# A change to a kernel

A Trainium2 kernel in raw Bass. Each change is traced through the code before it is run; then its result is given, and at the end why.

## The inputs

From the reference program:

~~~python
D_MODEL = 1024
BATCH = 1
SEQ = 256
DEPTH = 1
DEC_BATCH = 1
DEC_SEQ = 1024
PAST_LEN = 512
GRID_W = 64
HEAD_DIM = 64
ATTN_HEADS = 8
ATTN_KV_HEADS = 2
ATTN_GROUP = ATTN_HEADS // ATTN_KV_HEADS
ATTN_Q_W = ATTN_HEADS * HEAD_DIM
ATTN_KV_W = ATTN_KV_HEADS * HEAD_DIM
Q_BLOCK = 128
ROPE_THETA = 10000.0
DN_HEADS = 8
DN_DK = 64
DN_DV = 64
DN_K_W = DN_HEADS * DN_DK
DN_V_W = DN_HEADS * DN_DV
DN_DIRS = 2
CONV_W = 3
CONV_CH = 2 * DN_K_W + DN_V_W
CHUNK = 64
N_GROUPS = 4
EXPERTS_PER_GROUP = 4
N_EXPERTS = N_GROUPS * EXPERTS_PER_GROUP
TOP_K_IN_GROUP = 2
D_FF_EXPERT = 256
N_MOD = 6
EPS = 1e-6
IN_SPLITS = (ATTN_Q_W, ATTN_KV_W, ATTN_KV_W, DN_K_W, DN_K_W, DN_V_W,
             DN_DIRS * DN_HEADS, DN_DIRS * DN_HEADS, DN_V_W, D_MODEL, D_MODEL)
IN_W = ATTN_Q_W + 2 * ATTN_KV_W + 2 * DN_K_W + 2 * DN_V_W + 2 * DN_DIRS * DN_HEADS + 2 * D_MODEL
kernel_name = 'hybrid_flow_gqa_deltanet_hmoe_step'
~~~

The reference program's inputs, by name, type and shape:

~~~text
x_prompt: float32 [1, 256, 1024]
x_sample: float32 [1, 1024, 1024]
c: float32 [1, 1024]
cache_attn_k: float32 [1, 1, 2, 512, 64]
cache_attn_v: float32 [1, 1, 2, 512, 64]
state_delta: float32 [1, 1, 2, 8, 64, 64]
c_ctx: float32 [1024]
w_mod: float32 [1, 1024, 6144]
b_mod: float32 [1, 6144]
norm_mix: float32 [1, 1024]
norm_ffn: float32 [1, 1024]
norm_final: float32 [1024]
w_in: float32 [1, 1024, 4896]
q_norm: float32 [1, 64]
k_norm: float32 [1, 64]
conv_w: float32 [1, 3, 1536]
a_log: float32 [1, 2, 8]
dt_bias: float32 [1, 2, 8]
dn_norm: float32 [1, 64]
w_attn_br: float32 [1, 512, 1024]
w_dn_br: float32 [1, 512, 1024]
w_out: float32 [1, 1024, 1024]
w_rg: float32 [1, 1024, 4]
b_rg: float32 [1, 4]
w_re: float32 [1, 1024, 16]
b_re: float32 [1, 16]
w_gate_e: float32 [1, 16, 1024, 256]
w_up_e: float32 [1, 16, 1024, 256]
w_down_e: float32 [1, 16, 256, 1024]
~~~

## The kernel

This version passes the check below. Parts that the changes do not touch are left out, as marked.

~~~python
from contextlib import ExitStack
import itertools
import numpy as np
import concourse.bass as bass
from concourse import mybir
F32 = mybir.dt.float32
I32 = mybir.dt.int32
U32 = mybir.dt.uint32
ALU = mybir.AluOpType
ACT = mybir.ActivationFunctionType
AX = mybir.AxisListType
P = 128
D = 1024
KD = D // P
CTX, LAT, PAST = 256, 1024, 512
T = CTX + LAT
# ... lines 17 to 54 left out
    before = (part[:, None] < free[None, :]).astype(np.float32)
# ... lines 56 to 72 left out
def build(nc, a, outs):
    ctx = ExitStack()
    with ctx:
# ... lines 76 to 87 left out
        rows_d = nc.dram_tensor("row_scratch", [8 * KD, P], F32).ap()
# ... lines 89 to 97 left out
        ident, same_head, ones = take(P), take(P), take(P)
# ... lines 99 to 101 left out
        eye_st, neg_eye, rot, before, block_dir = take(C), take(C), take(P), take(P), take(2)
# ... lines 103 to 112 left out
        norm_mix, norm_ffn = prm[:, 64:72], prm[:, 72:80]
# ... lines 114 to 116 left out
        mod = sb("mod", [P, 48, 2])
        A1 = sb("A1", [P, KD, 2])
        A2 = sb("A2", [P, KD, 2])
# ... lines 120 to 122 left out
        stat = sb("stat", [P, 64])
# ... lines 124 to 129 left out
        R = sb("R", [P, KD * T + 12288 + 8704 + 12 * T])
        RB = KD * T
        R0, R4, R1, R3 = R[:, 0:RB], R[:, RB:RB + 12288], R[:, RB + 12288:RB + 20992], R[:, RB + 20992:RB + 20992 + 12 * T]
# ... lines 133 to 137 left out
        ps = ctx.enter_context(nc.psum_tensor("ps", [P, 8, 512], F32))
        block = ctx.enter_context(nc.Block())
        names = """cond_in params_in consts_in act_once  dve_once wmod_used mod_row mod_turned ss_ready rstdx_ready
          xn_ready xt_done xt_used mod_ready ht_dve ht_act w_used vw_in vba_used past_in pe_once gemm gemm_used conv_ready
          sigm_ready z_ready sq_ready ssq root_ready rot_mm rot_used y_ready tile_done   sp_out
# ... lines 143 to 148 left out
          rows_turned rows_in out_mm out_used h2_ready rout_mm rout_used
               pool_dma   ew_ready hst_mm hst_used gu_mm
          gu_sig hid_ready hidt_mm hidt_used dn_mm ysb_ready out_ready  dve_chain
          act_chain pool_chain arrivals""".split()
        rings = dict(tu_in=3, wmod_in=4, x_in=6, w_in=NW, mw_in=2, ew_in=RING_E, hs_in=2, y_in=8, h2_out=2, y_out=2)
        names += [f"{n}{i}" for n, k in rings.items() for i in range(k)]
        S = {n: sem(n) for n in names}
        counts = {n: 0 for n in names}
        def count(name):
            counts[name] += 1
            return counts[name]
# ... lines 160 to 164 left out
        EARLY, NMOD = 4, 12
        wmod_sb = [r.rearrange("p (k n) -> p k n", k=KD) for r in (R1[:, 0:4096], R1[:, 4096:8192], R3[:, 8192:12288], R4[:, 7424:11520])]
        wmod_late = R4[:, 7424:11520].rearrange("p (k n) -> p k n", k=KD)
        mod_row = sb("mod_row", [P, 2, P])
        def mod_strip(j):
            return wmod_sb[j] if j < EARLY else wmod_late
        w_sb = [R4[:, i * 1024:(i + 1) * 1024].rearrange("p (k n) -> p k n", k=KD) for i in range(NW)]
# ... lines 172 to 177 stand in the diff
            return 3 * n + g + (NT if n >= NA else 0)
        x_v = [a["x_prompt"][0].rearrange("(n p) d -> n p d", p=P), a["x_sample"][0].rearrange("(n p) d -> n p d", p=P)]
        def x_tile(n):
            return x_v[0][n] if n < 2 else x_v[1][n - 2]
        prm_rows = R4[:, 11520:11648]
        NX = 6
        xs = [R3[:, i * D:(i + 1) * D] for i in range(NX)]
        xn = [R3[:, (NX + i) * D:(NX + 1 + i) * D] for i in range(2)]
        junk = R3[:, 12288:12288 + D]
# ... lines 187 to 189 left out
        def scratch(n):
            base, r = (6144, R3) if n < NA else (0, R1)
# ... lines 192 to 197 left out
        cos_t, sin_t = R3[:, 1536:2560], R3[:, 2560:3584]
        dT = R3[:, :].rearrange("p (a t) -> p a t", a=12)
# ... lines 200 to 202 left out
                return qT[:, i, :]
            if kind == "ak":
                return kT[:, 0:T]
            return dT[:, {"dq": 0, "dk": 4, "dv": 8}[kind] + i, :]
# ... lines 207 to 213 stand in the diff
        diag = [R3[:, 13312 + g * 512:13312 + (g + 1) * 512].rearrange("p (a c) -> p a c", a=4) for g in range(2)]
        ast = R3[:, 14336:14336 + 64]
        sums = [ast[:, i * 8:(i + 1) * 8].rearrange("p (g a) -> p g a", g=2) for i in range(2)]
        inv_sum = ast[:, 16:24].rearrange("p (g a) -> p g a", g=2)
# ... lines 218 to 285 left out
        odT = R3[:, 0:4 * T].rearrange("p (a t) -> p a t", a=4)
        mT = R3[:, 4 * T:12 * T].rearrange("p (k t) -> p k t", k=KD)
# ... lines 288 to 298 left out
        row_pack, pack_turned = R4[:, 11648:11712], R4[0:64, 11712:11840]
# ... lines 300 to 305 left out
        gt = R3[:, 14400:14720].rearrange("p (n c) -> p n c", n=NT)
        zt = R3[:, 14720:15040].rearrange("p (n c) -> p n c", n=NT)
        zero_f = R3[:, 14400:14400 + 16 * PLANE // P]
        one_c, eps_head, eps_unit = epsc[:, 0:1], epsc[:, 2:3], epsc[:, 3:4]
        h2 = [R3[:, i * D:(i + 1) * D] for i in range(2)]
        h2T = [R3[:, (2 + i) * D:(3 + i) * D].rearrange("p (k t) -> p k t", k=KD) for i in range(2)]
        rw = R3[:, 4096:4096 + 160].rearrange("p (k n) -> p k n", k=KD)
        lg = R3[:, 4352:4352 + 200].rearrange("p (n c) -> p n c", n=NT)
        rs = R3[:, 4608:4608 + 3000]
        EW = 6144
        ew = [R[:, RB + o:RB + o + EW] for o in RING_AT]
        hs = [R3[:, 8192 + i * D:8192 + (i + 1) * D] for i in range(2)]
        hsT = [R3[:, 6144 + i * D:7168 + i * D].rearrange("p (k t) -> p k t", k=KD) for i in range(2)]
        hid = [R3[:, 10240 + i * 256:10240 + (i + 1) * 256] for i in range(2)]
        sgh = [R3[:, 10752 + i * 256:10752 + (i + 1) * 256] for i in range(2)]
        hidT = [R3[:, 11264 + i * 256:11264 + (i + 1) * 256].rearrange("p (k t) -> p k t", k=2) for i in range(2)]
        y_sb = [R3[:, 12032 + i * D:12032 + (i + 1) * D] for i in range(2)]
        rat = [4608]
        def rsc(*shape):
            n = int(np.prod(shape))
            rat[0] += n
            r = R3[:, rat[0] - n:rat[0]]
# ... lines 328 to 344 left out
        r_lane = R3[:, 11520:11520 + 2 * NT * P].rearrange("p (j c) -> p j c", c=P)
# ... lines 346 to 350 left out
        nf_row = R3[:, 14080:14080 + 1024]
# ... lines 352 to 360 left out
        def _(sp):
            def mod_load(j):
                sp.dma_start(mod_strip(j), w_mod_v[:, :, j * 512:(j + 1) * 512]).then_inc(S[f"wmod_in{j if j < EARLY else 0}"], 16)
# ... lines 364 to 388 left out
            for n in range(NA):
# ... lines 390 to 392 left out
            sp.wait_ge(S["wmod_used"], EARLY)
            mod_load(EARLY)
# ... lines 395 to 399 left out
                sp.dma_start(v_sb[:, NT:14, g * HD:(g + 1) * HD], a["cache_attn_v"][0, 0, g].rearrange("(n p) d -> p n d", p=P)).then_inc(S["past_in"], 16)
            for j in range(EARLY + 1, NMOD):
                sp.wait_ge(S["wmod_used"], j)
                mod_load(j)
# ... lines 404 to 416 stand in the diff
                strip(n)
            sp.wait_ge(S["dve_once"], 5)
            for h in range(2):
                for cp in range(2):
# ... lines 421 to 426 stand in the diff
            sp.sem_inc(S["arrivals"], 1)
            sp.wait_ge(S["arrivals"], 5 * 2)
            for n in range(NA + NW, len(TILES)):
                strip(n)
# ... lines 431 to 433 left out
            def inverses_back(b):
# ... lines 435 to 438 left out
                for x, src in enumerate((b_t, b_u)):
                    sp.dma_start(blocks_of(tu_d, 4 * x + 2 * (b % 2)), src).then_inc(S["tu_out"], 16)
# ... lines 441 to 456 left out
            for b in range(NCK // 2):
# ... lines 458 to 468 left out
                if b == CTX_CH:
                    sp.wait_ge(S["s_ready"], PAIRS * CTX_CH)
                    for d in range(2):
                        for h in range(2):
                            sp.dma_start(outs[4][0, 0, d].rearrange("(a h) k v -> h k a v", h=2)[h], S_ctx[h * HD:(h + 1) * HD, 4 * d:4 * d + 4, :]).then_inc(S["sp_out"], 16)
            sp.wait_ge(S["sp_out"], 272)
# ... lines 475 to 480 left out
            def rows_load(dst, first, n):
                src = bass.AP(rows_d.tensor, first * D, [[0, P], [1, n * D]])
                sp.dma_start(dst, src).then_inc(S["rows_in"], 16)
# ... lines 484 to 497 left out
            sp.dma_start(R4[:, 10240:12288].rearrange("p (k n) -> p k n", k=2), w_out_v[:, 0:2]).then_inc(S["rows_in"], 16)
            sp.dma_start(ow[2], w_out_v[:, 2]).then_inc(S["rows_in"], 16)
            sp.wait_ge(S["rows_in"], 64)
# ... lines 501 to 508 left out
            def x2_store(n):
                sp.wait_ge(S["out_used"], n + 1)
                sp.dma_start(sums_of(n), x2[:, n, :]).then_inc(S["sp_out"], 16)
# ... lines 512 to 517 left out
            sp.dma_start(rw[:, :, 0:4], a["w_rg"][0].rearrange("(k p) n -> p k n", p=P)).then_inc(S["rows_in"], 16)
            sp.dma_start(rw[:, :, 4:20], a["w_re"][0].rearrange("(k p) n -> p k n", p=P)).then_inc(S["rows_in"], 16)
            sp.wait_ge(S["rows_in"], 112)
# ... lines 521 to 525 left out
            def expert_load(e):
                b = ew[e % RING_E]
                for half, name in enumerate(("w_gate_e", "w_up_e")):
# ... lines 529 to 534 left out
            sp.dma_start(nf_row, a["norm_final"].unsqueeze(0).broadcast_to([P, D])).then_inc(S["rows_in"], 16)
# ... lines 536 to 558 left out
            for n in range(NT):
                sp.wait_ge(S["out_ready"], n + 1)
                sp.dma_start(y_out_v[0][n] if n < 2 else y_out_v[1][n - 2], x2[:, n, :]).then_inc(S["sp_out"], 16)
            sp.wait_ge(S["sp_out"], 272 + 32 * NT)
        @block.tensor
        def _(pe):
            mm = nc.tensor.matmul
            turn128 = nc.tensor.transpose
            def mod_rows(j, bank):
                if j < EARLY:
                    pe.wait_ge(S[f"wmod_in{j}"], 16)
                else:
                    pe.wait_ge(S["wmod_in0"], 16 * (j - EARLY + 2))
                if j - 1 > 0:
                    pe.wait_ge(S["mod_row"], 4 * (j - 1))
                for k in range(KD):
                    for q in range(4):
                        last = mm(ps[32 * q:32 * q + 2, bank, 0:P], cond_s[:, k, :], mod_strip(j)[:, k, q * P:(q + 1) * P],
                                  start=(k == 0), stop=(k == KD - 1))
                last.then_inc(S["wmod_used"], 1)
            def mod_turn(j, bank, col):
                pe.wait_ge(S["mod_row"], 4 * (j + 1))
                o = col + 8 * j
                mm(ps[:, bank, o:o + 8].rearrange("p (q c) -> p q c", q=4), mod_row[:, j % 2, :], ident.rearrange("p (q r) -> p q r", q=4)[:, :, 0:2],
                   start=True, stop=True).then_inc(S["mod_turned"], 1)
            def x_turned(n):
                pe.wait_ge(S["xn_ready"], n + 1)
                for h in range(2):
# ... lines 587 to 589 left out
                    for k in range(4):
                        last = turn128(ps[:, 1 + u % 4, k * P:(k + 1) * P], xn[n % 2][:, (4 * h + k) * P:(4 * h + k + 1) * P], ident)
                    last.then_inc(S["xt_done"], 1)
            pe.wait_ge(S["consts_in"], 32)
            for n in range(NX):
                x_turned(n)
                if n == 1:
                    pe.wait_ge(S["cond_in"], 16 * 14)
                    turn128(ps[:, 0, 0:P], prm_rows, ident).then_inc(S["mod_turned"], 1)
            pe.wait_ge(S["dve_once"], 2)
            mod_rows(0, 5)
            mod_rows(1, 6)
            for n in range(NX, NT):
                x_turned(n)
            for j in range(2, EARLY + 2):
                mod_turn(j - 2, 0, 0)
                if j < EARLY:
                    mod_rows(j, 5 + j % 2)
            def late_mod(j):
                if j - 1 >= EARLY:
                    mod_turn(j - 1, 7, P)
                if j < NMOD:
                    mod_rows(j, 7)
            def ring_free(u):
                if u - 3 > 0:
                    pe.wait_ge(S["gemm_used"], u - 3)
                if u - 3 - 3 * NA > 0:
                    pe.wait_ge(S["vba_used"], min(u - 3 - 3 * NA, NT))
            halves = [slice(0, C), slice(C, 2 * C)]
            def decays(n, bank):
                for d in range(2):
                    mm(ps[:, bank, 256 * d:256 * d + 256], after_bd[:, d, :], flat(gme[n % 2][:, 4 * d:4 * d + 4, :]), start=True, stop=True)
                mm(ps[:, bank + 1, :], same_head, flat(gme[n % 2]), start=True, stop=True).then_inc(S["decay_mm"], 1)
            def grams(n, bank):
                pe.wait_ge(S["e_ready"], PAIRS * (n + 1))
                pe.wait_ge(S["gr_ready"], n + 1)
                for a in range(PAIRS):
                    p, cols = a % 4, chunk_cols(n, a // 4)
                    for lo in halves:
                        last = mm(ps[lo, bank + a // 4, p * P:(p + 1) * P].rearrange("p (x c) -> p x c", x=2), dT[lo, 4 + p, cols],
                                  dT[lo, p:p + 5:4, cols], start=True, stop=True)
                last.then_inc(S["gram_mm"], 1)
            def gemm(n):
                pe.wait_ge(S[f"w_in{n % NW}"], strips_in(n))
                for g, (c0, w) in enumerate(GROUPS):
                    u = group(n, g)
                    ring_free(u)
                    for k in range(KD):
# ... lines 638 to 641 left out
                        last = mm(ps[:, u % 4, 0:w], w_sb[n % NW][:, k, :], hT[:, k, c0:c0 + w],
# ... lines 643 to 656 left out
            def ssq(n):
# ... lines 658 to 662 left out
                if 2 * min(n, NA) > 0:
                    pe.wait_ge(S["rot_used"], 2 * min(n, NA))
                for g, (c0, w) in enumerate(GROUPS):
                    mm(ps[:, 4 + g, 0:w], same_head, scratch(n)[1][:, c0:c0 + w], start=True, stop=True).then_inc(S["ssq"], 1)
            def rotate(n):
                pe.wait_ge(S["y_ready"], n + 1)
                for g in (1, 2):
                    c0, w = GROUPS[g]
                    mm(ps[:, 4 + g, 0:w], rot, out_of(n)[:, c0:c0 + w], start=True, stop=True).then_inc(S["rot_mm"], 1)
            def tiles(first, end):
                for n in range(first, end + 2):
                    if n < end:
                        gemm(n)
                    if first <= n - 2 < NA:
# ... lines 677 to 679 left out
            def values_betas(n):
                u = 3 * NA + n
                ring_free(u)
                for k in range(KD):
                    last = mm(ps[:, u % 4, 0:160], hT[:, k, n * P:(n + 1) * P], vw[:, k, :], start=(k == 0), stop=(k == KD - 1))
                last.then_inc(S["gemm"], 1)
            for n in range(NA):
                gemm(n)
                late_mod(EARLY + n)
                if n == 2:
                    pe.wait_ge(S["past_in"], 96)
                if n >= 2:
                    rotate(n - 2)
                if n >= 1:
                    ssq(n - 1)
# ... lines 695 to 705 stand in the diff
            pe.wait_ge(S["vba_used"], NT)
# ... lines 707 to 718 stand in the diff
            pe.wait_ge(S["arrivals"], 5 * 1)
            def scores(i, some):
                qt, h4 = QH[i]
                c0 = keys(qt)[0]
                for j, w in some:
# ... lines 724 to 726 left out
                    for g in range(2):
                        lo = slice(g * HD, (g + 1) * HD)
                        last = mm(ps[:, 2 * (u % 2) + g, 0:w], qT[lo, h4, qt * P:(qt + 1) * P], kT[lo, c0 + j * 512:c0 + j * 512 + w],
# ... lines 730 to 739 left out
            def turn(i, g):
                pe.wait_ge(S["p_ready"], 2 * i + g + 1)
                for j, w in slices(i):
                    v = TURN0[i, g] + j
                    bank_free(v)
                    for k in range(w // P):
                        last = turn128(ps[:, 4 + v % 3, k * P:(k + 1) * P], s_sb[i % 2][g][:, j * 512 + k * P:j * 512 + (k + 1) * P], ident)
                    last.then_inc(S["pt_mm"], 1)
            def values(i):
# ... lines 749 to 755 left out
                for j in range(nk):
                    for g in range(2):
                        lo = slice(g * HD, (g + 1) * HD)
                        last = mm(ps[lo, 7, (i % 4) * P:(i % 4 + 1) * P], v_sb[:, v0 + j, lo], pT[i % 2][g][:, j, :],
                                  start=(j == 0), stop=(j == nk - 1))
                last.then_inc(S["pv_mm"], 1)
            def spread(qt):
# ... lines 763 to 765 left out
                for g in range(2):
                    lo = slice(g * HD, (g + 1) * HD)
                    last = mm(ps[lo, 4 + v % 3, :], ones[:, 0:HD], diag[g].rearrange("p a c -> p (a c)"), start=True, stop=True)
# ... lines 769 to 785 left out
            tiles(NA, len(TILES))
# ... lines 787 to 790 left out
            def product(bank, lhs, rhs, start=True, stop=True, alone=True):
                for a in range(PAIRS):
                    for lo in halves:
                        last = mm(ps[lo, bank, a * C:(a + 1) * C], lhs(a)[lo], rhs(a)[lo], start=start and (alone or a == 0), stop=stop and (alone or a == PAIRS - 1))
# ... lines 795 to 852 left out
            def out_ssq(n):
# ... lines 854 to 856 left out
                for g, (c0, w) in enumerate(GROUPS):
                    mm(ps[:, 4 + g, 0:w], same_head, osq[n % 2][:, c0:c0 + w], start=True, stop=True).then_inc(S["ossq_mm"], 1)
            out_ssq(0)
            pe.wait_ge(S["once_in"], 16)
            for n in range(4):
                for g, (c0, w) in enumerate(GROUPS):
# ... lines 863 to 865 left out
                    for k in range(KD):
                        last = mm(ps[:, u % 4, 0:w], dgw[:, k, n * P:(n + 1) * P], hT[:, k, c0:c0 + w], start=(k == 0), stop=(k == KD - 1))
# ... lines 868 to 874 left out
            for u, (c, g) in enumerate(MU):
# ... lines 876 to 883 left out
                for x in range(2):
                    for k in range(KD):
                        mm(ps[:, o + x, 0:w], wk[:, x, k, :], hT[:, k, c0:c0 + w], start=(k == 0), stop=(k == KD - 1))
                    for k in range(4):
                        last = mm(ps[:, o + 2 + x, 0:w], wb[:, x, k, :], (aoT, odT)[x][:, k, c0:c0 + w], start=(k == 0), stop=(k == 3))
# ... lines 889 to 895 left out
            pe.wait_ge(S["rows_in"], 64)
# ... lines 897 to 906 left out
            def h2_turned(n):
                pe.wait_ge(S["h2_ready"], n + 1)
                for h in range(2):
# ... lines 910 to 912 left out
                    for k in range(4):
                        last = turn128(ps[:, 4 + u % 2, k * P:(k + 1) * P], h2[n % 2][:, (4 * h + k) * P:(4 * h + k + 1) * P], ident)
                    last.then_inc(S["hst_mm"], 1)
            def router(n):
                if n == 0:
                    pe.wait_ge(S["rows_in"], 112)
# ... lines 919 to 921 left out
                for k in range(KD):
                    last = mm(ps[:, 6 + n % 2, 0:20], h2T[n % 2][:, k, :], rw[:, k, :], start=(k == 0), stop=(k == KD - 1))
# ... lines 924 to 934 left out
            mm(ps[:, 4, 0:(NT + 1) * NE], before, flat(m_all), start=True, stop=False)
            for n in range(NT):
                last = mm(ps[:, 4, (n + 1) * NE:(NT + 1) * NE].rearrange("p (n e) -> p n e", e=NE), ones,
# ... lines 938 to 940 left out
            for j in range(2 * NT):
                last = mm(ps[:, 5, 0:MT], r_lane[:, j, :], r_hot[:, j, :], start=(j == 0), stop=(j == 2 * NT - 1))
            last.then_inc(S["pe_once"], 1)
            for j in range(2 * NT):
                last = mm(ps[:, 4, 256:256 + MT], r_lane[:, j, :], r_hot_w[:, j, :], start=(j == 0), stop=(j == 2 * NT - 1))
            last.then_inc(S["pe_once"], 1)
            pe.wait_ge(S["dve_once"], 9)
            def turn_slots(t):
                pe.wait_ge(S[f"hs_in{t % 2}"], landed(t, 2))
                for h in range(2):
                    if 2 * t - 1 + h > 0:
                        pe.wait_ge(S["hst_used"], 2 * NT + 2 * t - 1 + h)
                    for k in range(4):
                        last = turn128(ps[:, h, k * P:(k + 1) * P], hs[t % 2][:, (4 * h + k) * P:(4 * h + k + 1) * P], ident)
                    last.then_inc(S["hst_mm"], 1)
            def gate_up(t, at):
                for k in range(KD):
                    last = mm(ps[:, 2 + t % 2, :], hsT[t % 2][:, k, :], R[:, bass.ds(at + (RB + k * 512), 512)], start=(k == 0), stop=(k == KD - 1))
                last.then_inc(S["gu_mm"], 1)
            def down(t, at):
                pe.wait_ge(S["hidt_used"], t + 1)
                for h in range(2):
# ... lines 963 to 965 left out
                    for k in range(2):
                        last = mm(ps[:, 5 + u % 3, :], hidT[t % 2][:, k, :], R[:, bass.ds(at + (RB + 4096 + k * D + h * 512), 512)],
# ... lines 968 to 970 left out
            for t in range(MT + 1):
# ... lines 972 to 977 left out
                if t > 0:
                    pe.wait_ge(S["hid_ready"], t)
                    for k in range(2):
                        last = turn128(ps[:, 4, k * P:(k + 1) * P], hid[(t - 1) % 2][:, k * P:(k + 1) * P], ident)
# ... lines 982 to 990 left out
        def _(act):
            f = nc.scalar.activation
            act.wait_ge(S["dve_once"], 1)
            def mod_rows(j, bank):
                act.wait_ge(S["wmod_used"], j + 1)
                if j - 1 > 0:
                    act.wait_ge(S["mod_turned"], j)
                for q in range(4):
                    r = slice(32 * q, 32 * q + 2)
                    f(mod_row[r, j % 2, :], ps[r, bank, 0:P], ACT.Copy).then_inc(S["mod_row"], 1)
            def x_square(n):
                act.wait_ge(S[f"x_in{n % NX}"], landed(n, NX))
                f(junk, xs[n % NX], ACT.Square, accum_out=stat[:, n:n + 1]).then_inc(S["act_chain"], 1)
                act.wait_ge(S["act_chain"], count("act_chain"))
                f(stat[:, 16 + n:17 + n], stat[:, n:n + 1], ACT.Sqrt, bias=eps_unit, scale=1.0 / D).then_inc(S["ss_ready"], 1)
            def x_scaled(n):
# ... lines 1007 to 1009 left out
                f(xn[n % 2], xs[n % NX], ACT.Copy, scale=stat[:, 16 + n:17 + n]).then_inc(S["xn_ready"], 1)
            for first, end in ((0, NX), (NX, NT)):
# ... lines 1012 to 1016 left out
                if first == 0:
                    act.wait_ge(S["mod_ready"], 1)
                    f(cond_s[:], cond[:], ACT.Sigmoid).then_inc(S["act_once"], 1)
                    mod_rows(0, 5)
                    mod_rows(1, 6)
            mod_rows(2, 5)
            mod_rows(3, 6)
            act.wait_ge(S["mod_ready"], 2)
            for k in HT_ACT:
                for ci, (c0, c1) in enumerate(((0, CTX), (CTX, T))):
                    last = f(hT[:, k, c0:c1], hT[:, k, c0:c1], ACT.Identity, bias=mod[:, k, ci:ci + 1], scale=A1[:, k, ci:ci + 1])
                last.then_inc(S["ht_act"], 1)
            def roots(n):
                if stats(n):
                    if n > 0:
                        act.wait_ge(S["tile_done"], n)
                    for g, (c0, w) in enumerate(GROUPS):
                        act.wait_ge(S["ssq"], 3 * n + g + 1)
                        f(scratch(n)[3][:, c0:c0 + w], ps[:, 4 + g, 0:w], ACT.Sqrt, bias=eps_head if n < NA else eps_unit).then_inc(S["root_ready"], 1)
                        act.wait_ge(S["root_ready"], count("root_ready"))
            def exps(n, bank):
                act.wait_ge(S["decay_mm"], n + 1)
                for a in range(PAIRS):
                    d, p = a // 4, a % 4
                    f(gme[n % 2][:, a, :], ps[:, bank, a * C:(a + 1) * C], ACT.Exp, bias=decay_of(n, d, 0)[:, p:p + 1]).then_inc(S["e_ready"], 1)
# ... lines 1042 to 1045 left out
                f(growth[n % RING], bank8(bank + 1), ACT.Exp).then_inc(S["gr_ready"], 1)
            def tile(n, first):
# ... lines 1048 to 1050 left out
                for g, (c0, w) in enumerate(GROUPS):
# ... lines 1052 to 1060 left out
                if n < NA:
                    for g, (c0, w) in enumerate(GROUPS):
                        o = c0 + 1 if g == 0 else c0 + 3
                        signal = "sq_ready" if g == 2 else "act_chain"
                        f(sq[:, c0:c0 + w], raw[:, o:o + w], ACT.Square).then_inc(S[signal], 1)
                        act.wait_ge(S[signal], count(signal))
                else:
                    if n - NA + 1 > 0:
                        act.wait_ge(S["conv_ready"], n - NA + 1)
                    f(sq, tmp, ACT.Sigmoid).then_inc(S["sigm_ready"], 1)
                    act.wait_ge(S["sigm_ready"], count("sigm_ready"))
                    if n - NA + 1 > 0:
                        act.wait_ge(S["z_ready"], n - NA + 1)
# ... lines 1074 to 1076 left out
            def values_betas(n):
                u = 3 * NA + n
                act.wait_ge(S["gemm"], u + 1)
                f(v_sb[:, n, :], ps[:, u % 4, 0:P], ACT.Copy).then_inc(S["vba_used"], 1)
                f(ba[:, n, :], ps[:, u % 4, P:160], ACT.Copy).then_inc(S["gemm_used"], 1)
            act.wait_ge(S["params_in"], 16 * 4)
            for n in range(NA):
                tile(n, 0)
# ... lines 1085 to 1094 stand in the diff
            def probs(i, g):
                qt, h4 = QH[i]
                act.wait_ge(S["mx_ready"], 2 * i + g + 1)
                w = keys(qt)[1] * P
                f(s_sb[i % 2][g][:, 0:w], s_sb[i % 2][g][:, 0:w], ACT.Exp, bias=shift[i % 2][g],
# ... lines 1100 to 1108 left out
            for i in range(NQ + 2):
# ... lines 1110 to 1125 left out
                if i == 12:
                    act.wait_ge(S["dve_once"], 4)
                    f(gt, gt, ACT.Exp, scale=-1.0).then_inc(S["act_chain"], 1)
                    act.wait_ge(S["act_chain"], count("act_chain"))
                    f(gt, gt, ACT.Ln, bias=one_c).then_inc(S["act_chain"], 1)
                    act.wait_ge(S["act_chain"], count("act_chain"))
                    f(a_log[:], a_log[:], ACT.Exp).then_inc(S["act_once"], 1)
# ... lines 1133 to 1136 left out
            for n in range(NA, len(TILES)):
                tile(n, NA)
# ... lines 1139 to 1173 left out
            for n in range(4):
                if n - 1 > 0:
                    act.wait_ge(S["odn_ready"], n - 1)
                for g, (c0, w) in enumerate(GROUPS):
# ... lines 1178 to 1181 left out
                for g, (c0, w) in enumerate(GROUPS):
# ... lines 1183 to 1189 left out
            for u, (c, g) in enumerate(MU):
# ... lines 1191 to 1199 left out
            for n in range(NT + 1):
# ... lines 1201 to 1208 left out
                if n < NT:
                    act.wait_ge(S["out_used"], n + 1)
                    f(squares, x2[:, n, :], ACT.Square, accum_out=stat[:, 32 + n:33 + n]).then_inc(S["act_chain"], 1)
                    act.wait_ge(S["act_chain"], count("act_chain"))
                    f(stat[:, 32 + n:33 + n], stat[:, 32 + n:33 + n], ACT.Sqrt, bias=eps_unit, scale=1.0 / D).then_inc(S["ss_ready"], 1)
                    act.wait_ge(S["ss_ready"], NT + n + 1)
            act.wait_ge(S["dve_once"], 6)
            f(flat(r_e5), flat(r_e5), ACT.Exp).then_inc(S["act_once"], 1)
# ... lines 1217 to 1235 left out
            for n in range(NT):
                act.wait_ge(S[f"y_in{Y_IN[n]}"], 16 * Y_IN.count(Y_IN[n]))
                f(y_sb[0], x2[:, n, :], ACT.Square, accum_out=stat[:, 48 + n:49 + n]).then_inc(S["act_chain"], 1)
                act.wait_ge(S["act_chain"], count("act_chain"))
                f(stat[:, 48 + n:49 + n], stat[:, 48 + n:49 + n], ACT.Sqrt, bias=eps_unit, scale=1.0 / D).then_inc(S["ss_ready"], 1)
                act.wait_ge(S["ss_ready"], 2 * NT + n + 1)
        @block.vector
        def _(dve):
# ... lines 1244 to 1248 left out
            for col, x in ((0, 1.0), (2, HD * EPS), (3, EPS)):
                signal = "dve_once" if col == 3 else "dve_chain"
                v.memset(epsc[:, col:col + 1], x).then_inc(S[signal], 1)
                dve.wait_ge(S[signal], count(signal))
            def modulation(f0, f1, src):
                v.tensor_tensor(mod[:, f0:f1, :], src.rearrange("p (f c) -> p f c", c=2), bc(b_mod[:, f0:f1].unsqueeze(2), [f1 - f0, 2]), ALU.add).then_inc(S["dve_chain"], 1)
                dve.wait_ge(S["dve_chain"], count("dve_chain"))
            def scale_of(A_, f0, nw):
                v.scalar_tensor_tensor(A_[:], mod[:, f0:f0 + KD, :], 1.0, bc(nw[:].unsqueeze(2), [KD, 2]), ALU.add, ALU.mult).then_inc(S["dve_chain"], 1)
                dve.wait_ge(S["dve_chain"], count("dve_chain"))
            def root(n):
                dve.wait_ge(S["ss_ready"], n + 1)
                v.reciprocal(stat[:, 16 + n:17 + n], stat[:, 16 + n:17 + n]).then_inc(S["rstdx_ready"], 1)
            for first, end in ((0, NX), (NX, NT)):
                root(first)
                for n in range(first, end):
# ... lines 1265 to 1270 left out
                    if n == 1:
                        dve.wait_ge(S["mod_turned"], 1)
                        v.tensor_copy(prm[:], ps[:, 0, 0:P]).then_inc(S["mod_ready"], 1)
                if first == 0:
                    dve.wait_ge(S["act_once"], 1)
                    v.tensor_tensor(cond_s[:], cond_s[:], cond[:], ALU.mult).then_inc(S["dve_once"], 1)
                    dve.wait_ge(S["dve_once"], count("dve_once"))
            dve.wait_ge(S["mod_turned"], EARLY + 1)
            modulation(0, 4 * EARLY, ps[:, 0, 0:8 * EARLY])
            v.scalar_tensor_tensor(A1[:], mod[:, 8:16, :], 1.0, bc(norm_mix[:].unsqueeze(2), [KD, 2]), ALU.add, ALU.mult).then_inc(S["mod_ready"], 1)
            dve.wait_ge(S["mod_ready"], 2)
            for k in HT_DVE:
                for ci, (c0, c1) in enumerate(((0, CTX), (CTX, T))):
                    last = v.tensor_scalar(hT[:, k, c0:c1], hT[:, k, c0:c1], A1[:, k, ci:ci + 1], mod[:, k, ci:ci + 1], ALU.mult, ALU.add)
                last.then_inc(S["ht_dve"], 1)
            dve.wait_ge(S["params_in"], 16 * 4)
            v.tensor_scalar(qk_w[:], qk_w[:], 8.0, None, ALU.mult).then_inc(S["dve_chain"], 1)
            dve.wait_ge(S["dve_chain"], count("dve_chain"))
# ... lines 1289 to 1294 stand in the diff
                dve.wait_ge(S["root_ready"], 3 * n + 3)
                v.reciprocal(rstd, rstd).then_inc(S["dve_chain"], 1)
                dve.wait_ge(S["dve_chain"], count("dve_chain"))
                wcol = qk_w[:, 0:1] if TILES[n][0] == "aq" else qk_w[:, 1:2]
                for x, (c0, w, o) in enumerate(SEG):
# ... lines 1300 to 1305 stand in the diff
                    c0, w = GROUPS[g]
                    v.tensor_tensor(tmp[:, c0:c0 + w], ps[:, 4 + g, 0:w], sin_t[:, c0 - CTX:c0 - CTX + w], ALU.mult).then_inc(S["rot_used"], 1)
                    dve.wait_ge(S["rot_used"], count("rot_used"))
                v.tensor_tensor(y[:, CTX:T], y[:, CTX:T], cos_t, ALU.mult).then_inc(S["dve_chain"], 1)
                dve.wait_ge(S["dve_chain"], count("dve_chain"))
                v.tensor_tensor(y[:, CTX:T], y[:, CTX:T], tmp[:, CTX:T], ALU.add).then_inc(S["tile_done"], 1)
# ... lines 1312 to 1333 stand in the diff
                for j, w in some:
                    u = SLICE0[i] + j
                    dve.wait_ge(S["sc_mm"], u + 1)
                    if i - 2 >= 0:
                        dve.wait_ge(S["pt_mm"], TURN0[i - 1, 0])
# ... lines 1339 to 1361 left out
            for i in range(NQ + 3):
# ... lines 1363 to 1380 left out
                    v.tensor_scalar(zt[:, :, 0:16], ba[:, :, 0:16], -1.0, None, ALU.mult).then_inc(S["dve_chain"], 1)
                    dve.wait_ge(S["dve_chain"], count("dve_chain"))
                    v.tensor_tensor(zt[:, :, 16:32], ba[:, :, 16:32], bc(dt_b[:].unsqueeze(1), [NT, 16]), ALU.add).then_inc(S["dve_chain"], 1)
                    dve.wait_ge(S["dve_chain"], count("dve_chain"))
                    v.scalar_tensor_tensor(gt, zt, -1.0, zt, ALU.mult, ALU.max).then_inc(S["dve_once"], 1)
                    dve.wait_ge(S["dve_once"], count("dve_once"))
                    v.tensor_scalar(zt, zt, 0.0, None, ALU.max).then_inc(S["dve_chain"], 1)
                    dve.wait_ge(S["dve_chain"], count("dve_chain"))
                if i == 14:
                    dve.wait_ge(S["act_once"], 2)
                    v.tensor_tensor(gt, gt, zt, ALU.add).then_inc(S["dve_chain"], 1)
                    dve.wait_ge(S["dve_chain"], count("dve_chain"))
                    v.tensor_scalar(gt[:, :, 0:16], gt[:, :, 0:16], -1.0, None, ALU.mult).then_inc(S["dve_chain"], 1)
                    dve.wait_ge(S["dve_chain"], count("dve_chain"))
                    v.scalar_tensor_tensor(gt[:, :, 16:32], gt[:, :, 16:32], -1.0, bc(a_log[:].unsqueeze(1), [NT, 16]), ALU.mult, ALU.mult).then_inc(S["dve_chain"], 1)
                    dve.wait_ge(S["dve_chain"], count("dve_chain"))
                    for h in range(2):
                        v.tensor_copy(bg[:, 0, h], gt[:, :, 0:16].rearrange("p n (e h) -> p h n e", h=2)[:, h]).then_inc(S["dve_chain"], 1)
                        dve.wait_ge(S["dve_chain"], count("dve_chain"))
                        signal = "dve_once" if h else "dve_chain"
                        v.tensor_copy(bg[:, 1, h], gt[:, :, 16:32].rearrange("p n (e h) -> p h n e", h=2)[:, h]).then_inc(S[signal], 1)
                        dve.wait_ge(S[signal], count(signal))
# ... lines 1403 to 1405 left out
            def convolve(n):
# ... lines 1407 to 1409 left out
                for tap in (1, 0, 2):
                    wc = conv_w[:, n - ct, tap:tap + 1]
                    for x, (c0, w, o) in enumerate(SEG):
                        src = raw[:, o - 1 + tap:o - 1 + tap + w]
                        if tap == 1:
                            v.tensor_scalar(tmp[:, c0:c0 + w], src, wc, None, ALU.mult).then_inc(S["dve_chain"], 1)
                            dve.wait_ge(S["dve_chain"], count("dve_chain"))
                        else:
                            signal = "conv_ready" if tap == 2 and x else "dve_chain"
                            v.scalar_tensor_tensor(tmp[:, c0:c0 + w], src, wc, tmp[:, c0:c0 + w], ALU.mult, ALU.add).then_inc(S[signal], 1)
                            dve.wait_ge(S[signal], count(signal))
            def silu(n):
                _, sq, tmp, _ = scratch(n)
                if n - NA + 1 > 0:
                    dve.wait_ge(S["sigm_ready"], n - NA + 1)
# ... lines 1425 to 1440 left out
                v.tensor_tensor(at(b_tmp, 0, (i * i, 2), (i, i), (1, i)), at(b_inv, 0, (136, 2), (1, i), (16, i)), at(b_turn, i, (136, 2), (0, i), (16, i)), ALU.mult).then_inc(S["dve_chain"], 1)
                dve.wait_ge(S["dve_chain"], count("dve_chain"))
                v.tensor_reduce(at(b_inv, 16 * i, (136, 2), (1, i)), at(b_tmp, 0, (i * i, 2), (i, i), (1, i)), AX.X, ALU.add, negate=True).then_inc(S["dve_chain"], 1)
                dve.wait_ge(S["dve_chain"], count("dve_chain"))
            def corner():
                v.tensor_tensor(at(b_tmp, 0, (64, 8), (8, 8), (1, 8)), at(b_turn, 8, (1, 8), (0, 8), (16, 8)), at(b_inv, 0, (0, 8), (1, 8), (16, 8)), ALU.mult).then_inc(S["dve_chain"], 1)
                dve.wait_ge(S["dve_chain"], count("dve_chain"))
                v.tensor_reduce(at(b_mid, 0, (8, 8), (1, 8)), at(b_tmp, 0, (64, 8), (8, 8), (1, 8)), AX.X, ALU.add).then_inc(S["dve_chain"], 1)
                dve.wait_ge(S["dve_chain"], count("dve_chain"))
                v.tensor_tensor(at(b_tmp, 0, (64, 8), (8, 8), (1, 8)), at(b_inv, 136, (16, 8), (0, 8), (1, 8)), at(b_mid, 0, (0, 8), (1, 8), (8, 8)), ALU.mult).then_inc(S["dve_chain"], 1)
                dve.wait_ge(S["dve_chain"], count("dve_chain"))
                v.tensor_reduce(at(b_inv, 128, (16, 8), (1, 8)), at(b_tmp, 0, (64, 8), (8, 8), (1, 8)), AX.X, ALU.add, negate=True).then_inc(S["dve_chain"], 1)
                dve.wait_ge(S["dve_chain"], count("dve_chain"))
            def base(b, half):
                if half == 0:
                    dve.wait_ge(S["bt_in"], 16 * (b + 1))
                    v.tensor_scalar(b_turn, b_in, block_dir[:, 0:1], None, ALU.mult).then_inc(S["dve_chain"], 1)
                    dve.wait_ge(S["dve_chain"], count("dve_chain"))
                    v.scalar_tensor_tensor(b_turn, b_in.rearrange("p r c -> p c r"), block_dir[:, 1:2], b_turn, ALU.mult, ALU.add).then_inc(S["dve_chain"], 1)
# ... lines 1460 to 1462 left out
                else:
# ... lines 1464 to 1466 left out
                    for x, dst in enumerate((b_t, b_u)):
                        v.tensor_scalar(dst, b_inv, block_dir[:, x:x + 1], None, ALU.mult).then_inc(S["dve_chain"], 1)
                        dve.wait_ge(S["dve_chain"], count("dve_chain"))
                        signal = "base_done" if x else "dve_chain"
                        v.scalar_tensor_tensor(dst, b_inv.rearrange("p r c -> p c r"), block_dir[:, 1 - x:2 - x], dst, ALU.mult, ALU.add).then_inc(S[signal], 1)
                        dve.wait_ge(S[signal], count(signal))
# ... lines 1473 to 1480 left out
            for n in range(NA, len(TILES)):
# ... lines 1482 to 1495 left out
                if n - 1 >= NA and stats(n - 1):
# ... lines 1497 to 1560 left out
                    v.tensor_tensor(odT[:, n, c0:c0 + w], odT[:, n, c0:c0 + w], tdg[u % 2][:, 0:w], ALU.mult).then_inc(S["dve_chain"], 1)
# ... lines 1562 to 1568 left out
                    v.tensor_tensor(m1[x][:, 0:w], ps[:, 4 * (u % 2) + 2 + x, 0:w], sg[2 * (u % 2) + x][:, 0:w], ALU.mult).then_inc(S["dve_chain"], 1)
# ... lines 1570 to 1578 left out
            dve.wait_ge(S["rows_in"], 64)
            for n in range(NT + 2):
# ... lines 1581 to 1585 left out
                    v.tensor_tensor(x2[:, n, :], ps[:, b:b + 2, :].rearrange("p b c -> p (b c)"), gate_rows[:, ci, :], ALU.mult).then_inc(S["dve_chain"], 1)
# ... lines 1587 to 1591 left out
                if n < NT:
                    dve.wait_ge(S["ss_ready"], NT + n + 1)
                    v.reciprocal(stat[:, 32 + n:33 + n], stat[:, 32 + n:33 + n]).then_inc(S["dve_chain"], 1)
# ... lines 1595 to 1599 left out
                    if n == 0:
                        dve.wait_ge(S["rows_in"], 112)
                    v.scalar_tensor_tensor(h2[n % 2], x2[:, n, :], stat[:, 32 + n:33 + n], h2_rows[:, 0, ci, :], ALU.mult, ALU.mult).then_inc(S["dve_chain"], 1)
# ... lines 1603 to 1606 left out
                v.tensor_reduce(mx, x, AX.X, ALU.max).then_inc(S["dve_chain"], 1)
                dve.wait_ge(S["dve_chain"], count("dve_chain"))
                v.tensor_tensor(oh, x, bc(mx, [NT, 4]), ALU.is_equal).then_inc(S["dve_chain"], 1)
                dve.wait_ge(S["dve_chain"], count("dve_chain"))
                v.tensor_tensor(r_key, oh, bc(first4.unsqueeze(1), [NT, 4]), ALU.mult).then_inc(S["dve_chain"], 1)
                dve.wait_ge(S["dve_chain"], count("dve_chain"))
                v.tensor_reduce(r_seen, r_key, AX.X, ALU.max).then_inc(S["dve_chain"], 1)
                dve.wait_ge(S["dve_chain"], count("dve_chain"))
                v.tensor_tensor(oh, r_key, bc(r_seen, [NT, 4]), ALU.is_equal).then_inc(S["dve_chain"], 1)
# ... lines 1616 to 1621 left out
            v.tensor_tensor(r_e5[:, :, 0:4], lgG, bc(r_gm, [NT, 4]), ALU.subtract).then_inc(S["dve_chain"], 1)
            dve.wait_ge(S["dve_chain"], count("dve_chain"))
            big = r_big.rearrange("p (n e g) -> p n e g", n=NT, e=4)
            v.tensor_tensor(big, lg[:, :, 4:20].rearrange("p n (g e) -> p n e g", g=4), bc(r_ohg.unsqueeze(2), [NT, 4, 4]), ALU.mult).then_inc(S["dve_chain"], 1)
            dve.wait_ge(S["dve_chain"], count("dve_chain"))
            v.tensor_reduce(r_el, big, AX.X, ALU.add).then_inc(S["dve_chain"], 1)
            dve.wait_ge(S["dve_chain"], count("dve_chain"))
            top(r_el, r_m1, r_oh1)
            v.scalar_tensor_tensor(r_el2, r_oh1, -3e38, r_el, ALU.mult, ALU.add).then_inc(S["dve_chain"], 1)
            dve.wait_ge(S["dve_chain"], count("dve_chain"))
            top(r_el2, r_m2, r_oh2)
            v.tensor_tensor(r_e5[:, :, 4:5], r_m2, r_m1, ALU.subtract).then_inc(S["dve_once"], 1)
            dve.wait_ge(S["dve_once"], count("dve_once"))
            for oh, dst in ((r_oh1, m_one), (r_oh2, m_two)):
                v.tensor_tensor(by_group(dst), bc(oh.unsqueeze(2), [NT, 4, 4]), bc(r_ohg.unsqueeze(3), [NT, 4, 4]), ALU.mult).then_inc(S["dve_chain"], 1)
# ... lines 1637 to 1639 left out
            v.tensor_tensor(m_all[:, 0:NT, :], m_one, m_two, ALU.add).then_inc(S["dve_once"], 1)
            dve.wait_ge(S["dve_once"], count("dve_once"))
            v.tensor_copy(tok_f.rearrange("p (k n) -> p k n", k=2), tok_i[:]).then_inc(S["dve_chain"], 1)
            dve.wait_ge(S["dve_chain"], count("dve_chain"))
            v.tensor_scalar(tok_f, tok_f, 1.0, None, ALU.add).then_inc(S["dve_chain"], 1)
            dve.wait_ge(S["dve_chain"], count("dve_chain"))
            v.tensor_scalar(lane_no, tok_f[:, 0:1], -float(P), None, ALU.add).then_inc(S["dve_chain"], 1)
            dve.wait_ge(S["dve_chain"], count("dve_chain"))
            dve.wait_ge(S["act_once"], 3)
            v.tensor_reduce(r_gm, r_e5[:, :, 0:4], AX.X, ALU.add).then_inc(S["dve_chain"], 1)
            dve.wait_ge(S["dve_chain"], count("dve_chain"))
            v.tensor_scalar(r_m1, r_e5[:, :, 4:5], 1.0, None, ALU.add).then_inc(S["dve_chain"], 1)
            dve.wait_ge(S["dve_chain"], count("dve_chain"))
            v.tensor_tensor(r_gm, r_gm, r_m1, ALU.mult).then_inc(S["dve_chain"], 1)
# ... lines 1654 to 1753 left out
            for t in range(MT + 1):
# ... lines 1755 to 1761 left out
                if t == 1:
                    dve.wait_ge(S["rows_in"], 144)
# ... lines 1764 to 1777 left out
        def _(pool):
# ... lines 1779 to 1812 left out
            for qt in range(NT):
# ... lines 1814 to 1816 left out
                for h in range(2):
                    g.tensor_tensor(diag[h], ident.unsqueeze(1).to_broadcast([P, 4, P]), inv_sum[:, h].unsqueeze(2).to_broadcast([P, 4, P]), ALU.mult).then_inc(S["diag_ready"], 1)
            pool.sem_inc(S["arrivals"], 1)
            pool.wait_ge(S["arrivals"], 5 * 2)
            for n in range(NA, NA + 2):
                raw = scratch(n)[0]
                for c0, w in ((0, 1), (257, 2), (1283, 1)):
                    signal = "pad_zeroed" if (n, c0) == (NA + 1, 1283) else "pool_chain"
                    g.memset(raw[:, c0:c0 + w], 0.0).then_inc(S[signal], 1)
                    pool.wait_ge(S[signal], count(signal))
# ... lines 1827 to 1834 left out
            def decayed(out, s, x, signal):
                for d in range(2):
                    g.tensor_tensor(out[:, 4 * d:4 * d + 4, :], dT[:, 4 * x:4 * x + 4, chunk_cols(s, d)],
                                    growth[s % RING][:, 4 * d:4 * d + 4, :], ALU.mult).then_inc(S[signal], 1)
# ... lines 1839 to 1880 left out
            for t in range(MT + 4):
# ... lines 1882 to 1887 left out
                if u >= 0:
                    if u == 0:
                        pool.wait_ge(S["dve_once"], 10)
                        pool.wait_ge(S["sp_out"], 272 + 16 * NT)
# ... lines 1892 to 1915 left out
~~~

## The check

Each version is built for the chip and then run in the instruction-level simulator with its race detector on. The run must end, and the outputs must be finite and agree with the reference within bounds. A version can fail by a data race, a semaphore race, a deadlock, NaN or inf, wrong values, a read of memory that it has not written, or a refusal by the build. The simulator fills memory that was never written with NaN and refuses most reads of bytes that still belong to an earlier tile.

## Change 1, to the kernel above

~~~diff
--- before.py
+++ after.py
@@ -172,6 +172,7 @@
         vw = R4[:, 6144:6144 + 1280].rearrange("p (k n) -> p k n", k=KD)
         TILES = [("ak", 0)] + [("aq", i) for i in range(4)] + [(n, i) for n in ("dq", "dk", "dv") for i in range(4)]
         NA = 5
+        LATE_BEHIND = {3: EARLY + NA, 6: EARLY + NA + 1, 9: EARLY + NA + 2}
         def strips_in(n):
             return 16 * sum(2 if TILES[m][0] == "aq" else 1 for m in range(n % NW, n + 1, NW))
         def group(n, g):
@@ -207,7 +208,7 @@
         def stats(n):
             return TILES[n][0] != "dv"
         past = R3[:, 0:2 * 4 * P].rearrange("p (n c) -> p n c", c=P)
-        ktok = R3[:, 1024:1024 + 2 * P].rearrange("p (n c) -> p n c", c=P)
+        ktok = R3[:, 14464:14464 + 2 * P].rearrange("p (n c) -> p n c", c=P)
         s_sb = [[R3[:, (2 * i + g) * 1536:(2 * i + g + 1) * 1536] for g in range(2)] for i in range(2)]
         pT = [[R3[:, 6144 + (2 * i + g) * 1536:6144 + (2 * i + g + 1) * 1536].rearrange("p (n c) -> p n c", c=P) for g in range(2)] for i in range(2)]
         ou = [R3[:, 12288 + i * 512:12288 + (i + 1) * 512].rearrange("p (a c) -> p a c", a=4) for i in range(2)]
@@ -404,13 +405,11 @@
             sp.wait_ge(S["vba_used"], NT)
             for g in range(2):
                 sp.dma_start(outs[3][0, 0, g].rearrange("(n p) d -> p n d", p=P), v_sb[:, 0:2, g * HD:(g + 1) * HD]).then_inc(S["sp_out"], 16)
+            sp.wait_ge(S["mod_ready"], 4)
+            sp.dma_start(rows_d, pack_turned).then_inc(S["rows_in"], 16)
             sp.wait_ge(S["dve_once"], 3)
             for g in range(2):
                 sp.dma_start(outs[2][0, 0, g].rearrange("(n p) d -> p n d", p=P), ktok[:, :, g * HD:(g + 1) * HD]).then_inc(S["sp_out"], 16)
-            sp.wait_ge(S["mod_ready"], 4)
-            sp.dma_start(rows_d, pack_turned).then_inc(S["rows_in"], 16)
-            sp.wait_ge(S["sp_out"], 64)
-            sp.wait_ge(S["rows_in"], 16)
             sp.sem_inc(S["arrivals"], 1)
             sp.wait_ge(S["arrivals"], 5 * 1)
             for n in range(NA, NA + NW):
@@ -421,6 +420,7 @@
                     for x in range(2):
                         sp.dma_start(bg_st[h * C:(h + 1) * C, x, cp], bg[cp * C:(cp + 1) * C, x, h]).then_inc(S["sp_out"], 16)
             sp.wait_ge(S["sp_out"], 192)
+            sp.wait_ge(S["rows_in"], 16)
             sp.wait_ge(S["ot_used"], NT)
             sp.dma_start(attn_d, oT).then_inc(S["sp_out"], 16)
             sp.wait_ge(S["sp_out"], 208)
@@ -695,11 +695,11 @@
             pe.wait_ge(S["vw_in"], 32)
             for n in range(NT):
                 values_betas(n)
-                if n == 1:
+                if n in LATE_BEHIND:
+                    late_mod(LATE_BEHIND[n])
+                if n == 4:
                     rotate(NA - 2)
                     ssq(NA - 1)
-                if n % 3 == 2:
-                    late_mod(EARLY + NA + n // 3)
             late_mod(NMOD)
             rotate(NA - 1)
             pe.wait_ge(S["gemm_used"], 3 * NA + NT)
@@ -707,12 +707,12 @@
             for n in range(4):
                 last = turn128(ps[:, 2, n * P:(n + 1) * P], past[:, n, :], ident)
             last.then_inc(S["pe_once"], 1)
+            pe.wait_ge(S["mod_ready"], 3)
+            mm(ps[0:64, 0, 0:P], row_pack, ident, start=True, stop=True).then_inc(S["rows_turned"], 1)
             pe.wait_ge(S["tile_done"], NA)
             for n in range(2):
                 last = turn128(ps[:, 3, n * P:(n + 1) * P], kT[:, n * P:(n + 1) * P], ident)
             last.then_inc(S["pe_once"], 1)
-            pe.wait_ge(S["mod_ready"], 3)
-            mm(ps[0:64, 0, 0:P], row_pack, ident, start=True, stop=True).then_inc(S["rows_turned"], 1)
             pe.wait_ge(S["pe_once"], 2)
             pe.wait_ge(S["rows_turned"], 1)
             pe.sem_inc(S["arrivals"], 1)
@@ -1085,10 +1085,12 @@
                 mod_rows(EARLY + n, 7)
             for n in range(NT):
                 values_betas(n)
-                if n == 3:
+                if n in LATE_BEHIND:
+                    mod_rows(LATE_BEHIND[n], 7)
+                if n == 4:
                     roots(NA - 1)
-                if n % 3 == 2:
-                    mod_rows(EARLY + NA + n // 3, 7)
+            f(stat[:, 63:64], one_c, ACT.Exp).then_inc(S["act_chain"], 1)
+            act.wait_ge(S["act_chain"], count("act_chain"))
             act.wait_ge(S["gemm_used"], 3 * NA + NT)
             act.sem_inc(S["arrivals"], 1)
             act.wait_ge(S["arrivals"], 5 * 1)
@@ -1289,6 +1291,14 @@
             v.tensor_scalar(dnn_w[:], dnn_w[:], 8.0, None, ALU.mult).then_inc(S["dve_chain"], 1)
             dve.wait_ge(S["dve_chain"], count("dve_chain"))
             SEG = [(0, 256, 1), (256, 1024, 259)]
+            def rows_modulated():
+                dve.wait_ge(S["mod_turned"], NMOD + 1)
+                modulation(4 * EARLY, 4 * NMOD, ps[:, 7, P + 8 * EARLY:P + 8 * NMOD])
+                scale_of(A2, 32, norm_ffn)
+                for r, src in enumerate((mod[:, 16:24, :], A2[:], mod[:, 24:32, :], mod[:, 40:48, :])):
+                    signal = "mod_ready" if r == 3 else "dve_chain"
+                    v.tensor_copy(row_pack[:, 16 * r:16 * r + 16].rearrange("p (c k) -> p k c", c=2), src).then_inc(S[signal], 1)
+                    dve.wait_ge(S[signal], 3 if r == 3 else count(signal))
             def norm_tile(n):
                 raw, _, tmp, rstd = scratch(n)
                 y = out_of(n)
@@ -1300,6 +1310,8 @@
                     signal = "y_ready" if x else "dve_chain"
                     v.scalar_tensor_tensor(y[:, c0:c0 + w], raw[:, o:o + w], wcol, rstd[:, c0:c0 + w], ALU.mult, ALU.mult).then_inc(S[signal], 1)
                     dve.wait_ge(S[signal], count(signal))
+                if n == NA - 1:
+                    rows_modulated()
                 dve.wait_ge(S["past_in"], 96)
                 for g in (1, 2):
                     dve.wait_ge(S["rot_mm"], 2 * n + g)
@@ -1312,22 +1324,15 @@
                 dve.wait_ge(S["tile_done"], count("tile_done"))
             for n in range(NA):
                 norm_tile(n)
-            dve.wait_ge(S["mod_turned"], NMOD + 1)
-            modulation(4 * EARLY, 4 * NMOD, ps[:, 7, P + 8 * EARLY:P + 8 * NMOD])
-            scale_of(A2, 32, norm_ffn)
-            for r, src in enumerate((mod[:, 16:24, :], A2[:], mod[:, 24:32, :], mod[:, 40:48, :])):
-                signal = "mod_ready" if r == 3 else "dve_chain"
-                v.tensor_copy(row_pack[:, 16 * r:16 * r + 16].rearrange("p (c k) -> p k c", c=2), src).then_inc(S[signal], 1)
-                dve.wait_ge(S[signal], 3 if r == 3 else count(signal))
             dve.wait_ge(S["pe_once"], 1)
             v.tensor_copy(kT[:, T:T + PAST], ps[:, 2, :]).then_inc(S["dve_chain"], 1)
             dve.wait_ge(S["dve_chain"], count("dve_chain"))
+            dve.wait_ge(S["rows_turned"], 1)
+            v.tensor_copy(pack_turned, ps[0:64, 0, 0:P]).then_inc(S["mod_ready"], 1)
+            dve.wait_ge(S["mod_ready"], 4)
             dve.wait_ge(S["pe_once"], 2)
             v.tensor_copy(flat(ktok), ps[:, 3, 0:2 * P]).then_inc(S["dve_once"], 1)
             dve.wait_ge(S["dve_once"], count("dve_once"))
-            dve.wait_ge(S["rows_turned"], 1)
-            v.tensor_copy(pack_turned, ps[0:64, 0, 0:P]).then_inc(S["mod_ready"], 1)
-            dve.wait_ge(S["mod_ready"], 4)
             dve.sem_inc(S["arrivals"], 1)
             dve.wait_ge(S["arrivals"], 5 * 1)
             def score_slices(i, some):
~~~

### Trace

1. Hunks in order.
   - `LATE_BEHIND` = {3: 9, 6: 10, 9: 11} is added.
   - `ktok` moves from R3[1024:1280] to R3[14464:14720].
   - SP sends `pack_turned` before `ktok`. It drops `sp_out >= 64` and moves `rows_in >= 16` to after `sp_out >= 192`.
   - PE places late_mod(9), (10), (11) at n = 3, 6, 9, and rotate(3)/ssq(4) at n = 4.
   - PE turns `row_pack` into bank 0 before turning kT into bank 3.
   - ACT mirrors the placement and adds an Exp into `stat[:, 63:64]`.
   - DVE wraps the row modulation in `rows_modulated`, called inside norm_tile(4). The `pack_turned` copy now precedes the `ktok` copy.

2. Late strips, PE against ACT.
   - Before, j = 9, 10, 11 came at n = 2, 5, 8; the values of j are unchanged.
   - At n = 3 PE runs mod_turn(8), which waits `mod_row >= 36`. ACT mod_rows(8) after tile(4) supplies that. PE mod_rows(9) then needs `wmod_in0 >= 112`, and SP issues mod_load(9) after `wmod_used >= 9`, already given by mod_rows(8).
   - ACT mod_rows(9) waits `wmod_used >= 10` and `mod_turned >= 9`. The parameter turn plus turns 0..7 make 9.
   - At n = 6, mod_turn(9) needs 40, which ACT gave after n = 3.
   - At n = 9, mod_turn(10) needs 44. Then late_mod(12) needs 48, from ACT after its values_betas(9). The final `mod_turned` is 1 + 12 = 13, so the sequence does not block.

3. rotate(3), ssq(4) and roots(4).
   - PE values_betas(4) has u = 19 and waits `gemm_used >= 16` and `vba_used >= 1`, which need only ACT's values_betas(0).
   - ssq(4) waits `rot_used >= 8`, from DVE norm_tile(3), after rotate(3). ACT roots(4) waits `tile_done >= 4` and `ssq` up to 15.
   - ACT reaches roots(4) after mod_rows(9), whose PE producer is already past at n = 3. Banks 4 to 6 are rewritten only after `rot_used`. The body of `tile` that runs roots(3) is left out, but the diff does not alter it.

4. Does `rows_modulated` inside norm_tile(4) wait on something behind rotate(4)? It waits `mod_turned >= NMOD + 1` = 13. PE issues `late_mod(NMOD)` before `rotate(NA - 1)`, and nothing before that on PE needs DVE after `y_ready` 5. ACT's mod_rows(11) needs only PE and its own roots(4), which needs `tile_done` 4. There is no cycle.
   - DVE reads bank 7, columns 160 to 223. ACT's last read of bank 7 finished before mod_turn(11), by `mod_row >= 48`. PE next writes banks 5 and 6 (rotate), then 2 and 0. No bank conflict arises.
   - `dve_chain` counts are taken at the call, in program order, each followed by its wait. `mod_ready` goes 1, 2, 3, matching the literal 3.

5. `row_pack` turn moved up. PE waits `mod_ready >= 3`, which DVE gives before it waits for rot_mm, and rotate(4) is already issued. Bank 0 last held u = 24 (15 + 9), read by ACT; `gemm_used >= 25` and `vba_used >= NT` are both waited first. DVE may read bank 2 while PE writes bank 0, and bank 0 while PE writes bank 3. These are different banks, so the PSUM bank collision rule of the Trainium skill's PSUM page is kept.

6. DVE order. It waits `pe_once` 1, copies kT, waits `rows_turned` 1, copies `pack_turned` (`mod_ready` 4), waits `pe_once` 2 and copies `ktok`. PE produces these in the same order. `dve_once` reaches 3 at `ktok`: epsc 1, cond_s 2, ktok 3. SP waits in the matching order, `mod_ready` 4 then `dve_once` 3. The handshake is consistent.

7. The ACT addition. `stat` has 64 columns. The printed uses end at 57, so column 63 is inside and free of them. `one_c` is `epsc[:, 0:1]`, set to 1.0 before `dve_once` 1, for which ACT waits at its start. exp(1) is finite. The increment and wait use the counted `act_chain`.

8. The removed waits. `sp_out >= 64` used to stand before SP's `arrivals` increment. It showed that two stores of `v_sb` and two of `ktok` had landed before any engine entered attention. `rows_in >= 16` did the same for `rows_d`. Now SP increments `arrivals` with these in flight.
   - `v_sb[:, 0:2]` is only read in the printed attention code, and `sp_out >= 192` precedes the second arrival.
   - The new strips 5 onward write `w_sb` below `vw` at R4 6144 if NW is at most 6. `pack_turned` is R4 11712:11840. The remaining R4 uses in attention are left out.
   - Totals: 64 + 8·16 = 192, so that wait still covers all earlier stores.

9. Who touches R3[14464:14720] after the `ktok` copy? `s_sb` covers 0:6144, `pT` 6144:12288, `ou` 12288:13312, `diag` 13312:14336 and `ast` 14336:14400. These are clear. Scratch for n < NA may reach there, but the `ktok` copy follows `pe_once` 2, behind `tile_done >= NA`, so its users are finished.
   - `gt = R3[:, 14400:14720]` covers all of `ktok`. DVE writes it inside the attention loop with `v.scalar_tensor_tensor(gt, zt, -1.0, zt, ALU.mult, ALU.max)`, whose `dve_once` 4 ACT awaits at i == 12. ACT then rewrites it in place.

10. Is the `ktok` store complete before that `gt` write? The store reads `ktok[:, :, g * HD:(g + 1) * HD]` and signals only `sp_out`. The printed waits on `sp_out` are SP's 192, which stands behind `dve_once >= 5` and so after the `gt` writes, and later ones. DVE's `arrivals >= 5` covers the issue of the DMA, not its completion. By the Trainium skill's DMA page, only the full completion increment shows that a transfer is done. The `gt` write depends on `ba`, `zt` and the PE/ACT attention semaphores, and no printed one carries the store's completion. Two accesses to R3[14464:14720], a DMA read and a DVE write, are therefore unordered. Time distance (about twelve attention steps) makes corruption improbable but orders nothing. Part of the DVE block before the `zt` lines is left out; the old code gave it no reason to wait for `sp_out`, as SP's `sp_out >= 64` then stood before its `arrivals` increment.

11. Weighing. The schedule shows no deadlock, PSUM reuse is guarded, and values should stay right. The one fault followed to an end is the write-after-read race between the `outs[2]` stores and `gt`, opened by the new `ktok` address together with the dropped `sp_out >= 64`. The race detector is expected to report it. A left-out wait, or a detector that ignores widely separated accesses, would let the version through.

Verdict before the run: it fails with a data race (chance of passing: 33 in 100).

### Result

The version failed with a data race.

~~~text
RaceCondition: Single-core race (core 0)
WRITE(R) without proper synchronization with prior op READ(R) that updates pool_dma to 128, but this WRITE only waited on pool_dma >= 0. The prior op is SDMA packets on SWDGE queue 0 (qPoolDynamic) engines 0,1,2,3,4,5,6,7,8,9,10,11,12,13,14,15 (#25 on engine 0).
Prior Instruction I-20928 :  PL DMACopy out=[dt.float32@tu_scratch_set+465920:[[520, 128], [1, 520]]] in=[dt.float32@R_set+45632:[[46592, 128], [1, 520]]] queue=qPoolDynamic mode=Copy oob_is_err=True cce_op=AluOpType.bypass single_packet=False ant_dge_precooked=False  update:S[pool_dma]+=16
Current Instruction I-17405 : DVE TensorCopy wait:S[pe_once]>=2 out=[dt.float32@R_set+45696:[[46592, 128], [1, 256]]] in=[dt.float32@ps_set+1536:[[4096, 128], [1, 256]]]  update:S[dve_once]++1
~~~

## Trying a fix

The message sets DVE's `ktok` copy against a Pool DMA out of R. R3 begins at column 10240 + 20992 = 31232, so the DMA's 45632, 520 columns wide, is `zero_f`, R3[14400:14920]; the copy's 45696 is R3[14464:14720], inside it. The DMA brings `pool_dma` to 128; the copy waits on `pe_once` and inherits only `pool_dma` 0. The new `ktok` line set this off; step 9 overlooked `zero_f`. A repair needs bytes outside `zero_f`, `gt` and `zt`: R3[15040:15296] fits below 15360 and needs no count of left-out Pool DMAs. The 320-column `bg` likely lies there. A DVE wait for `sp_out` 64 before the `zt` writes orders it behind the stores and keeps step 10's race shut.

~~~diff
--- before.py
+++ after.py
@@ -209,5 +209,5 @@
             return TILES[n][0] != "dv"
         past = R3[:, 0:2 * 4 * P].rearrange("p (n c) -> p n c", c=P)
-        ktok = R3[:, 14464:14464 + 2 * P].rearrange("p (n c) -> p n c", c=P)
+        ktok = R3[:, 15040:15040 + 2 * P].rearrange("p (n c) -> p n c", c=P)
         s_sb = [[R3[:, (2 * i + g) * 1536:(2 * i + g + 1) * 1536] for g in range(2)] for i in range(2)]
         pT = [[R3[:, 6144 + (2 * i + g) * 1536:6144 + (2 * i + g + 1) * 1536].rearrange("p (n c) -> p n c", c=P) for g in range(2)] for i in range(2)]
@@ -1384,4 +1384,5 @@
                     probs_turned(i - 1, 1)
                 if i == 10:
+                    dve.wait_ge(S["sp_out"], 64)
                     v.tensor_scalar(zt[:, :, 0:16], ba[:, :, 0:16], -1.0, None, ALU.mult).then_inc(S["dve_chain"], 1)
                     dve.wait_ge(S["dve_chain"], count("dve_chain"))
~~~

The new columns avoid the Pool DMA's source, `gt` and `zt`. SP issues four stores, 64 counts, before its first arrival, so the added wait cannot block; the next `sp_out` increments follow `dve_once` 5 and so the wait. `dT` follows SP's 192 and the second arrival. The chief risk is a left-out R3 tail user earlier in attention, or an R4 user meeting the still unfinished `pack_turned` store. Those unknowns leave a pass likely, not certain. Chance of passing: 74 in 100.

The patched version passed the check.

The run confirms the new address; the patched version was not run on a chip. The move cures the reported race. It also separates `ktok` from `gt`, so neither the reported race nor step 10's pair needs the added `sp_out` wait. That "The 320-column `bg` likely lies there" is a guess at left-out lines: if it holds, the wait orders DVE's writes of `bg` behind the stores; if not, the wait is more order than the printed lines need. That R3[15040:15296] has no other user at that time also rests on left-out lines, and only the pass speaks for it. "A repair needs bytes outside" is too strong: a DVE wait for Pool's DMAs before the copy could also cure the reported race. With the added `sp_out` wait, DVE's `zt` work cannot start before the four stores land.

## Why change 1 failed

The deciding rule is the race detector's: an engine's write over bytes that a DMA reads must be ordered behind that DMA's completion; by the Trainium skill's DMA page, of the DMA's count only the full increment shows that it is done. The `arrivals` wait comes after the copy, so it cannot order it. In the earlier kernel the same copy wrote R3[1024:1280], and that address protected it. A chip is exposed too: a late DMA could carry key values instead of zeros into `tu_scratch`. No run shows how likely that is.

The trace in hindsight. The forecast was right, but by a wrong cause: step 10 settled on the `outs[2]` stores against the `gt` write, not on the copy itself. Step 9 decided the miss. It asks who touches the columns after the copy, and its list of views leaves out `zero_f`, which a Pool DMA may still be reading. Its "its users are finished" can hold for the scratch of the tiles, but not for all users of the columns, since `pe_once` says nothing of that DMA. Step 11's "The race detector is expected to report it" did not come true: the detector reported another pair, which needs only the new address and not the dropped `sp_out >= 64`. The counts in steps 2 to 4 that decide against a deadlock hold on recount. Step 10's own pair rests on left-out DVE lines and the failing run does not settle it; the patched version lacks it. Its "about twelve attention steps" fits ACT's wait at `i == 12`; the context of the second diff puts DVE's `gt` write at `i == 10`. The message names no fault in the reordered waits.

To carry over. When a buffer moves inside a hand-laid arena, compare its new range with every view of those columns, including constant blocks that an asynchronous DMA reads, and find what orders each earlier use before the first new write: for an engine's write over bytes that a DMA reads, that is the DMA's completion. Check as well what holds later writers of those columns behind the buffer's own last read.
